# A change to a kernel

A Trainium2 kernel in raw Bass. Each change is traced through the code before it is run; then its result is given, and at the end why.

## The inputs

From the reference program:

~~~python
D_MODEL = 1024
BATCH = 1
SEQ = 256
DEPTH = 2
N_A_LAYERS = DEPTH // 2
N_B_LAYERS = DEPTH - N_A_LAYERS
D_FF = 2816
CHUNK = 128
GMLP_HALF = 2 * D_MODEL
GMLP_GROUPS = 16
GMLP_GROUP_DIM = GMLP_HALF // GMLP_GROUPS
N_HEADS = 8
QK_NOPE = 128
QK_ROPE = 64
V_DIM = 128
KV_RANK = 256
Q_RANK = 512
Q_BLOCK = 128
ROPE_THETA = 10000.0
RMS_EPS = 1e-6
LN_EPS = 1e-5
NEG_INF = -1e30
DEPTH_2 = 1
RET_HEADS = 4
RET_DK = 64
RET_DV = 128
RET_QK = RET_HEADS * RET_DK
RET_V = RET_HEADS * RET_DV
FOX_HEADS = 8
FOX_DH = 64
FOX_W = FOX_HEADS * FOX_DH
D_FF_2 = -(-8 * D_MODEL // (3 * 256)) * 256
ROPE_BASE = 10000.0
EPS = 1e-6
IN_SIZES = (RET_QK, RET_QK, RET_V, RET_V, FOX_W, FOX_W, FOX_W, FOX_HEADS, D_MODEL, D_MODEL)
IN_COLS = sum(IN_SIZES)
_drawn_inputs = setup_inputs
def setup_inputs(seed=0):
    out = dict(first_inputs(seed))
    for name, value in second_inputs(seed + 1).items():
        if name != "x":
            out[name + "_2"] = value
    return out
def setup_inputs(seed=0):
    import zlib
    import numpy as np
    out = dict(_drawn_inputs(seed))
    spreads = {}
    factors = {'ffn_post_g': 3.545,
     'mix_pre_g': 2.775,
     'gmlp_ln_g': 6.568,
     'gmlp_ln_b': 6.641,
     'gmlp_b_s': 4.179,
     'kv_norm_g': 4.416,
     'kv_a_norm_g': 4.601,
     'mla_q_norm_g': 8.0,
     'g_mix_2': 6.411,
     'g_ret_norm_2': 8.0,
     'g_fox_q_2': 8.0,
     'g_fox_k_2': 8.0,
     'g_ffn_2': 7.154}
    for name, (base, spread) in spreads.items():
        noise = np.random.default_rng([zlib.crc32(name.encode()), seed]).standard_normal(out[name].shape)
        drawn = base * np.exp(spread * noise) if base else spread * noise
        out[name] = __import__('jax').numpy.asarray(drawn.astype(out[name].dtype))
    for name, factor in factors.items():
        out[name] = (out[name] * factor).astype(out[name].dtype)
    return out
~~~

## The kernel

This version passes the check below. Parts that the changes do not touch are left out, as marked.

~~~python
from contextlib import ExitStack
import math
import numpy as np
import concourse.bass as bass
from concourse import mybir
ALU = mybir.AluOpType
ACT = mybir.ActivationFunctionType
AX_X = mybir.AxisListType.X
F32 = mybir.dt.float32
F32R = mybir.dt.float32r
I32 = mybir.dt.int32
P = 128
BANK = 512
SLOTS = 6
# ... lines 15 to 36 left out
    half = rope // 2
# ... lines 38 to 47 left out
def build(nc, a, out):
    S, D = a["x"].shape[1:]
    TT = S // P
# ... lines 51 to 58 left out
    R_Q = a["mla_q_norm_g"].shape[1]
    ROPE = a["w_dkv"].shape[1] - R_KV
    H = 8
# ... lines 62 to 73 left out
    with ctx:
# ... lines 75 to 77 left out
        def sem(name):
            if name not in sems:
                sems[name] = ctx.enter_context(nc.semaphore(name))
            return sems[name]
# ... lines 82 to 95 left out
        half_neg = sb("half_neg", [P, 40])
# ... lines 97 to 101 left out
        ps = ctx.enter_context(nc.psum_tensor("ps", [P, 8, BANK], F32))
# ... lines 103 to 123 left out
        qlat = view(5248, TT, R_Q)
        qnt = view(6272, H, S)
# ... lines 126 to 128 left out
        p_sb = view(10880, 3, 3 * P)
        pt_sb = view(12032, 2, 3 * P)
# ... lines 131 to 174 left out
        def st(name, n=1):
            if name not in cols:
                cols[name] = (at[0], n)
                at[0] += n
                assert at[0] <= 400
            c, n = cols[name]
            return stat[:, c:c + n]
# ... lines 182 to 221 left out
        slot_used = [sem(f"slot_used{i}") for i in range(SLOTS)]
        W_OUT = [0, 1, 2, 3, 4, 5] + [2, 3, 4, 5, 0, 1] + [2, 3, 4, 5]
        DKV = [0, 1, 2, 3]
        UKV = [4, 5, 2, 3]
        DQ = [0, 1, 2, 3]
        UQ = [4, 5, 0, 1, 2, 3, 4, 5]
        WO = [0, 1, 4, 5, 2, 3, 4, 5]
        RET_O = [4, 5, 0, 1]
        FOX_O = [4, 5, 2, 3]
        OUT2 = [0, 1, 4, 5, 2, 3, 4, 5]
        MIX2 = [Z_GT, Z_QR, Z_QF, Z_KF, Z_VR, Z_VF, Z_AR, Z_AR + BANK, Z_AF, Z_AF + BANK]
        MIX2_BANK = [4, 6, 4, 6, 4, 6, 4, 4, 4, 4]
        FOX_TURN_BANK = ((0, 1), (6, 7))
        YR_BANK, YF_BANK = (2, 4), (0, 6)
        ROPE_BANK, NOPE_BANK = (6, 2), ((4, 5), (1, 3))
        block = ctx.enter_context(nc.Block())
        @block.sync
        def _(sp):
            use = [0] * SLOTS
            def take(s):
                use[s] += 1
                return use[s] - 1
            def load(s, n, first, second):
                if not (isinstance(n, int) and n == 0):
                    sp.wait_ge(lo_done[s], n)
                for dst, src in (first, second):
# ... lines 248 to 263 left out
            def ffn_rest(w_gate, w_up, w_down, between=(), following=None):
# ... lines 265 to 270 left out
                parts = len(between) + 1
                for part in range(parts):
# ... lines 273 to 277 left out
                    if part < len(between):
                        between[part]()
# ... lines 280 to 283 left out
                for f in range(2):
                    for half in range(2):
                        cut = slice(half * BANK, (half + 1) * BANK)
# ... lines 287 to 289 left out
            def ffn(w_gate, w_up, w_down, between=(), following=None):
                ffn_first(w_gate, w_up)
                ffn_rest(w_gate, w_up, w_down, between, following)
            def tile512(s, n, w, col):
                load(s, n, (pair(s)[:, 0, :], w[:, 2 * s, bass.ds(col, BANK)]),
                     (pair(s)[:, 1, :], w[:, 2 * s + 1, bass.ds(col, BANK)]))
            def wide(w, col0, tiles):
                base = list(use)
                with sp.Fori(0, tiles) as i:
                    for s in range(4):
                        tile512(s, i + base[s], w, i * BANK + col0)
# ... lines 301 to 343 left out
            wide(w_in, HALF + BANK, 1)
# ... lines 345 to 372 left out
            for i, s in enumerate(UQ):
                w = uq[:, i % 4, (i // 4) * 768:(i // 4 + 1) * 768]
                load(s, take(s), (raw[:, s, 0:384], w[:, 0:384]), (raw[:, s, 384:768], w[:, 384:768]))
            all_rows(WO, chunked(a["mla_w_o"][0]))
# ... lines 377 to 415 left out
            for t in range(TT):
                for half in range(2):
                    sp.wait_ge(sem("h_new"), 29 + 2 * t + half)
                    cut = slice(half * BANK, (half + 1) * BANK)
# ... lines 420 to 422 left out
        def _(pool):
# ... lines 424 to 428 left out
            step(nc.gpsimd.memset(half_neg[:], -0.5))
# ... lines 430 to 444 left out
        def _(act):
            use = [0] * SLOTS
            seen = {}
# ... lines 448 to 451 left out
            def high(s, n, gain=None, width=None, each=None):
                act.wait_ge(raw_in[s], n * 32 + 32)
                if not (isinstance(n, int) and n == 0):
                    act.wait_ge(slot_used[s], n)
# ... lines 456 to 464 left out
            def take(s):
                use[s] += 1
                return use[s] - 1
            def highs(slots, gain=None, width=None):
                for s in slots:
                    high(s, take(s), gain, width)
# ... lines 471 to 475 left out
            def tile0():
                act.wait_ge(sem("tile0_done"), count("tile0_done"))
            def ffn_first(name, pre):
# ... lines 479 to 485 left out
                act.wait_ge(slot_used[3], use[3])
                gated_tile(1, pre)
                more(3)
            def ffn_rest(name, pre, then=None):
                base, b = [n - 1 for n in use], seen.get("hid_full", 0)
                def turned_hidden(j):
                    act.wait_ge(sem("hid_full"), j + (b + 1))
                    nc.scalar.copy(hthi[:].rearrange("p c n -> p (c n)"), ps[:, 6, :]).then_inc(sem("ht_high"), 1)
                def turned_tile(t):
# ... lines 495 to 499 left out
                    for f in range(2 * t):
                        act.wait_ge(*latest(4 + f))
                        nc.scalar.copy(hthi[:, f, cut], ps[:, 6 + f, 0:P]).then_inc(sem("ht_high"), 1)
                turned_hidden(0)
                with act.Fori(1, NF - 1) as j:
                    for s in range(3):
                        high(s, j + base[s], name)
                    act.wait_ge(slot_used[3], j + base[3])
# ... lines 508 to 517 left out
                for f in range(2):
                    act.wait_ge(sem(f"end_in{f}"), 32 * n)
                    nc.scalar.copy(xhi[:, f, :], xraw[:, f, :]).then_inc(sem("x_high"), 1)
# ... lines 521 to 523 left out
                last = slot_used[3], use[3]
# ... lines 525 to 535 left out
            def latest(s):
                return slot_used[s], use[s]
            def squares(src, name, t, part):
                if sum_before[name]:
                    act.wait_ge(sem("sum_ready"), sum_before[name])
                nc.scalar.activation(sq_out[:, 0:src.shape[-1]] if part is None
                                     else sq_out[:, part * BANK:(part + 1) * BANK], src, ACT.Square,
# ... lines 543 to 547 left out
            def h_squares(name, t):
                count("h_new", 2)
                act.wait_ge(sem("h_new"), seen["h_new"])
                squares(h[:, t, :], f"{name}{t}", t, None)
            def flip_high(t, bank, at=0):
                act.wait_ge(sem("flip_full"), count("flip_full"))
                nc.scalar.copy(kthi[:, at:at + 4, t * P:(t + 1) * P], ps[:, bank, :].rearrange("p (c n) -> p c n", c=4)
                               ).then_inc(sem("flip_high"), 1)
            def after_ffn(post, pre, rest):
                acc_squares(post, 0, 0)
                tile0()
# ... lines 559 to 562 left out
                flip_high(0, 6)
                flip_high(0, 7, 4)
# ... lines 565 to 567 left out
                flip_high(1, 6)
                flip_high(1, 7, 4)
                h_squares(pre, 1)
            def after_rows(post, pre, done, then):
# ... lines 572 to 575 left out
                else:
                    acc_squares(post, 0, 0)
                    tile0()
# ... lines 579 to 581 left out
                flip_high(0, 6)
                if post:
                    acc_squares(post, 1, 0)
                flip_high(0, 7, 4)
# ... lines 586 to 589 left out
                nc.scalar.activation(st("table"), half_neg[:, 0:1], ACT.Silu)
                flip_high(1, 6)
                flip_high(1, 7, 4)
                h_squares(pre, 1)
            def wide(pairs, gain, root, func, dst, then, opening, between=None):
                base = list(use)
                def tile(i, par, more, first=False):
                    def evacuate(t):
                        return nc.scalar.activation(dst(t, i * 1024 + par * BANK), ps[:, 4 + 2 * par + t, :], func,
                                                    scale=st(f"r_{root}{t}"))
                    if first:
                        act.wait_ge(*rooted(root + "0"))
                        tile0()
# ... lines 603 to 607 left out
                    act.wait_ge(slot_used[3], i * 2 + (base[3] + par))
# ... lines 609 to 614 left out
                tile(0, 0, more(0, 0), opening)
                tile(0, 1, more(0, 1))
                if between:
                    between()
# ... lines 619 to 630 left out
            flip_high(0, 6)
            flip_high(0, 7, 4)
            act.wait_ge(sem("gcol_ready"), 1)
            highs([0, 1, 2, 3], "ffn00")
            act.wait_ge(sem("x_in1"), 16)
            squares(h[:, 1, :], "pre_ffn001", 1, None)
            flip_high(1, 6)
            flip_high(1, 7, 4)
            ffn_first("ffn00", "pre_ffn00")
            highs([4, 5])
# ... lines 641 to 646 left out
            def spatial_weights():
                for r in range(GROUPS // 4):
                    act.wait_ge(sem("wst_full"), r + 1)
                    nc.scalar.copy(wst[:, 4 * r:4 * r + 4, :].rearrange("p g t -> p (g t)"), ps[:, r, :]
                                   ).then_inc(sem("wst_ready"), 1)
            wide(4, "mix0", "pre_mix0", ACT.Gelu_apprx_tanh, lambda t, c: vu[:, t, bass.ds(c, BANK)], following(), True,
                 spatial_weights)
            highs([4, 5])
            for r in range(GROUPS // 2):
                act.wait_ge(sem("flip_full"), count("flip_full"))
                nc.scalar.copy(kthi[:, 2 * r:2 * r + 2, :].rearrange("p c n -> p (c n)"), ps[:, 6 + r % 2, :]
                               ).then_inc(sem("flip_high"), 1)
                if r >= 2 and r < 7:
                    highs(W_OUT[2 * r + 2:2 * r + 4])
# ... lines 661 to 663 left out
            highs([4, 5])
# ... lines 665 to 667 left out
            def ukv_high(i):
                high(UKV[i], take(UKV[i]), width=UNIT, each=gain_col["kva"] + i % 2)
# ... lines 670 to 674 left out
            tile0()
# ... lines 676 to 685 left out
            nc.scalar.copy(kthi[:, 8:10, :].rearrange("p c n -> p (c n)"), ps[:, 6, :]).then_inc(sem("flip_high"), 1)
            act.wait_ge(sem("krt_full"), 1)
            for e in range(2):
                own = slice(64 * e, 64 * e + 64)
                nc.scalar.copy(krt2[own, e, :], ps[own, 7, 0:S]).then_inc(sem("krt_ready"), 1)
# ... lines 691 to 697 left out
            for half in range(2):
                for b in range(2):
                    act.wait_ge(sem("knt_full"), 2 * half + b + 1)
                    nc.scalar.copy(knt[:, 4 * half + 2 * b:4 * half + 2 * b + 2, :].rearrange("p c n -> p (c n)"),
                                   ps[:, 4 + b, :]).then_inc(sem("knt_ready"), 1)
                if half == 0:
                    highs([4, 5])
# ... lines 705 to 707 left out
            after_ffn("post_ffn10", "pre_mix1", rest)
            def uq_high(i):
                high(UQ[i], take(UQ[i]), width=768, each=gain_col["q"] + i % 4)
            def q_out(t):
                act.wait_ge(*rooted(f"pre_mix1{t}"))
                nc.scalar.activation(qlat[:, t, :], ps[:, 4 + t, :], ACT.Copy,
                                     scale=st(f"r_pre_mix1{t}")).then_inc(sem("qlat_ready"), 1)
            def q_squares(t):
# ... lines 716 to 750 stand in the diff
                        for t in range(TT):
                            blk = probs[:, i % 3, 0:P] if t == 0 else probs[:, i % 3, P:3 * P]
# ... lines 753 to 758 stand in the diff
                                       ).then_inc(sem(kind + "_pt_ready"), 1)
                        if after:
                            after(i - 1)
            def outputs_high(i):
                act.wait_ge(sem("flip_full"), count("flip_full"))
                nc.scalar.copy(kthi[:, i:i + 2, :].rearrange("p c n -> p (c n)"), ps[:, 7, :]
# ... lines 765 to 779 stand in the diff
            ffn_first("ffn11", "pre_ffn11")
            highs([4, 5])
            rest = ffn_rest("ffn11", "pre_ffn11", following("mix2"))
            after_ffn("post_ffn11", "pre_mix2", rest)
            act.wait_ge(sem("f_gained"), 1)
            act.wait_ge(*latest(4))
            nc.scalar.copy(f_high_low[:, :, 0:8], raw[:, 4, 0:8 * KC].rearrange("p (c n) -> p c n", c=KC)
# ... lines 787 to 790 left out
            def mix2_out(n, t, func=ACT.Copy):
                return nc.scalar.activation(z[:, t, MIX2[n]:MIX2[n] + BANK], ps[:, MIX2_BANK[n] + t, :], func,
# ... lines 793 to 800 left out
            tile0()
# ... lines 802 to 808 left out
            for n in range(1, 4):
                for s in range(3):
                    more(s)
                if n == 3:
                    act.wait_ge(sem("logf_x"), 1)
                    nc.scalar.activation(logf[:, 1, :], logf[:, 1, :], ACT.Exp, scale=-1.0).then_inc(sem("logf_e"), 1)
# ... lines 815 to 817 left out
                for t in range(TT):
                    ins = mix2_out(n, t)
                    if n >= 2:
                        ins = nc.scalar.activation(fg[:, t, (n - 2) * BANK:(n - 1) * BANK], ps[:, MIX2_BANK[n] + t, :],
# ... lines 822 to 830 left out
            for r in range(2):
                act.wait_ge(sem("rqk_full"), r + 1)
                nc.scalar.copy(rqk_t[:, 2 * r:2 * r + 2, :].rearrange("p c n -> p (c n)"), ps[:, r, :]
# ... lines 834 to 851 left out
            nc.scalar.activation(st("table"), half_neg[:, 0:1], ACT.Exp)
            highs(RET_O[0:2])
            mix2_half(6, 0)
            fox_turned(1, 0, qpad)
            def fox_exp(i):
                act.wait_ge(sem("fox_max_ready"), i + 1)
                for t in range(TT):
                    blk = p2_sb[:, i % 3, 0:P] if t == 0 else p2_sb[:, i % 3, P:3 * P]
                    k = t * H + i
                    ins = nc.scalar.activation(blk, blk, ACT.Exp, bias=st(f"fox_nmax{i}", TT)[:, t:t + 1],
                                               accum_out=st("fox_sums", TT * H)[:, k:k + 1])
                ins.then_inc(sem("fox_exp_done"), 1)
            def fox_probs(i):
                act.wait_ge(sem("fox_pt_full"), i + 1)
                nc.scalar.copy(pt2_sb[:, i % 2, :], ps[:, 6, 0:3 * P]).then_inc(sem("fox_pt_ready"), 1)
            def flip_high_pair(c, bank):
                act.wait_ge(sem("flip_full"), count("flip_full"))
                nc.scalar.copy(kthi[:, c:c + 2, :].rearrange("p c n -> p (c n)"), ps[:, bank, :]
                               ).then_inc(sem("flip_high"), 1)
# ... lines 871 to 873 left out
            for i in range(H):
                if i >= 2:
                    fox_probs(i - 2)
                if i % 2 == 0:
# ... lines 878 to 885 left out
                    else:
                        highs(RET_O[2:3])
                        fox_exp(i)
                        highs(RET_O[3:4])
                        highs(FOX_O[2:3])
                        mix2_half(n, 1)
                        highs(FOX_O[3:4])
                else:
                    fox_exp(i)
                    if i == 1:
                        flip_high(0, 2, 8)
                        flip_high(1, 3, 8)
# ... lines 898 to 900 left out
            highs(FOX_O[0:1])
# ... lines 902 to 906 left out
            highs(FOX_O[1:2])
            sigmoid(Z_AF, 0)
            flip_high_pair(14, 6)
            highs(OUT2[0:2])
            sigmoid(Z_AF, 1)
            highs(OUT2[2:4])
            count("tile0_done")
            flip_high(0, 4)
            flip_high(0, 5, 4)
            flip_high(1, 6)
            flip_high(1, 7, 4)
            highs(OUT2[4:6])
            highs(OUT2[6:8])
            after_rows(None, "pre_ffn2", None, following("ffn2"))
            ffn_first("ffn2", "pre_ffn2")
            highs([4, 5])
            ffn_rest("ffn2", "pre_ffn2")
        @block.vector
        def _(dve):
            use = [0] * SLOTS
            seen = {}
            own = [0]
            def count(name, by=1):
                seen[name] = seen.get(name, 0) + by
                return seen[name]
# ... lines 932 to 938 left out
            def low(s, n, gain=None, width=None, each=None):
                dve.wait_ge(hi_done[s], n + 1)
                if gain is not None:
                    for c in range(2):
                        cut, k = slice(c * BANK, c * BANK + (width or BANK)), gain_col[gain] + 2 * s + c
                        ins = nc.vector.scalar_tensor_tensor(out=wlo[:, s, cut], in0=raw[:, s, cut], scalar=gcol[:, k:k + 1],
                                                             in1=f32(whi[:, s, cut]), op0=ALU.mult, op1=ALU.subtract)
                elif each is not None:
                    ins = nc.vector.scalar_tensor_tensor(out=wlo[:, s, 0:width], in0=raw[:, s, 0:width],
                                                         scalar=gcol[:, each:each + 1], in1=f32(whi[:, s, 0:width]),
                                                         op0=ALU.mult, op1=ALU.subtract)
                else:
                    w = slice(0, width or UNIT)
                    ins = nc.vector.tensor_tensor(wlo[:, s, w], raw[:, s, w], f32(whi[:, s, w]), ALU.subtract)
                ins.then_inc(lo_done[s], 1)
            def take(s):
                use[s] += 1
                return use[s] - 1
            def lows(slots, gain=None, width=None):
                for s in slots:
                    low(s, take(s), gain, width)
            def following(gain=None, width=None):
                return lambda s: low(s, take(s), gain, width)
# ... lines 962 to 1040 left out
            def tile0():
                dve.wait_ge(sem("tile0_done"), count("tile0_done"))
            def flip_low(t, bank, at=0):
                dve.wait_ge(sem("flip_high"), count("flip_high"))
                cut = slice(t * P, (t + 1) * P)
                nc.vector.tensor_tensor(ktlo[:, at:at + 4, cut], ps[:, bank, :].rearrange("p (c n) -> p c n", c=4),
                                        f32(kthi[:, at:at + 4, cut]), ALU.subtract).then_inc(sem("kt_ready"), 1)
            def flip_low_pair(c, bank):
                dve.wait_ge(sem("flip_high"), count("flip_high"))
                nc.vector.tensor_tensor(ktlo[:, c:c + 2, :].rearrange("p c n -> p (c n)"), ps[:, bank, :],
                                        f32(kthi[:, c:c + 2, :]).rearrange("p c n -> p (c n)"), ALU.subtract
                                        ).then_inc(sem("kt_ready"), 1)
# ... lines 1053 to 1066 left out
            def after_rows(post, k, done, then):
                def renewed(t):
                    if post:
                        renew(post, t)
                    else:
                        for half in range(2):
                            cut = slice(half * BANK, (half + 1) * BANK)
# ... lines 1074 to 1081 left out
                else:
                    tile0()
                renewed(0)
                then(2)
                flip_low(0, 6)
                then(3)
                flip_low(0, 7, 4)
# ... lines 1089 to 1094 left out
                flip_low(1, 6)
                flip_low(1, 7, 4)
# ... lines 1097 to 1150 left out
            flip_low(0, 6)
            flip_low(0, 7, 4)
            lows([0, 1, 2, 3], "ffn00")
            flip_low(1, 6)
            flip_low(1, 7, 4)
            ffn_first("ffn00", "pre_ffn00")
            lows([4, 5])
# ... lines 1158 to 1163 left out
            V_TILES = HALF // BANK
            for k in range(2 * V_TILES):
                if k + 1 < 2 * V_TILES:
                    lows([0, 1, 2, 3], "mix0")
                else:
                    lows([0, 1, 2, 3])
                if k < V_TILES:
                    dve.wait_ge(sem("wide_read"), 2 + k + 1)
                    for t in range(TT):
                        mark(nc.vector.bn_stats(st("bn", 48)[:, (4 * t + k) * 6:(4 * t + k) * 6 + 6],
                                                v_sb[:, t, k * BANK:(k + 1) * BANK]))
# ... lines 1175 to 1202 left out
            for r in range(GROUPS // 2):
# ... lines 1204 to 1206 left out
                if r == 0:
                    lows([4, 5])
                if r >= 2 and r < 7:
                    lows(W_OUT[2 * r + 2:2 * r + 4])
# ... lines 1211 to 1213 left out
            lows([4, 5])
# ... lines 1215 to 1219 left out
            def ukv_low(i):
                low(UKV[i], take(UKV[i]), width=UNIT, each=gain_col["kva"] + i % 2)
# ... lines 1222 to 1251 left out
            for half in range(2):
                dve.wait_ge(*v_done[half])
                nc.vector.tensor_copy(v_mla[:, :, half * 512:(half + 1) * 512], ps[:, 6:8, :]).then_inc(sem("v_read"), 1)
                if half == 0:
                    lows([4, 5])
            more(2)
            more(3)
            rest = ffn_rest("ffn10", "pre_kv", following("mix1"))
            after_ffn("post_ffn10", 3, rest)
            def uq_low(i):
                low(UQ[i], take(UQ[i]), width=768, each=gain_col["q"] + i % 4)
            uq_low(0)
# ... lines 1264 to 1271 stand in the diff
            def rotate_queries(half):
                dve.wait_ge(sem("qrope_full"), half + 1)
                for t in range(TT):
                    rotate(qrope[:, t, 4 * half:4 * half + 4, :],
                           ps[:, ROPE_BANK[half], t * 256:t * 256 + 256].rearrange("p (h r) -> p h r", h=4),
                           rcos[:, t, :], rsin[:, t, :], 4, rope_t)
                settle()
# ... lines 1279 to 1282 left out
            def mask_max(kind, i, bank, dst):
                mx = st(f"{kind}_mx{i % 2}", TT)
# ... lines 1285 to 1288 left out
                ins.then_inc(sem(kind + "_masked"), 1)
                dve.wait_ge(sem(kind + "_masked"), i + 1)
                return mx
            def softmax(kind, probs, after):
                def masked(i):
                    dve.wait_ge(sem(kind + "_scores_full"), i + 1)
                    if i >= 3:
                        dve.wait_ge(sem(kind + "_pt_full"), i - 2)
                    mx = mask_max(kind, i, 4 + i % 2, probs[:, i % 3, :])
                    nc.vector.tensor_tensor(st(f"{kind}_nmax{i}", TT), mx, st("q_nscale", TT), ALU.mult
                                            ).then_inc(sem(kind + "_max_ready"), 1)
                def normed(i):
                    dve.wait_ge(sem(kind + "_exp_done"), i + 1)
                    rcp = st(f"{kind}_rcp{i % 2}", TT)
                    mark(nc.vector.reciprocal(rcp, st(f"{kind}_sum{i % 2}", TT)))
                    settle()
                    nc.vector.tensor_scalar(probs[:, i % 3, 0:P], probs[:, i % 3, 0:P], rcp[:, 0:1], None, ALU.mult)
                    nc.vector.tensor_scalar(probs[:, i % 3, P:3 * P], probs[:, i % 3, P:3 * P], rcp[:, 1:2], None,
                                            ALU.mult).then_inc(sem(kind + "_p_ready"), 1)
                masked(0)
                for i in range(H):
                    if i + 1 < H:
                        masked(i + 1)
                    normed(i)
                    if i >= 1:
                        after(i - 1)
                after(H - 1)
# ... lines 1316 to 1324 stand in the diff
            dve.wait_ge(sem("mask_in"), 16)
            dve.wait_ge(*rooted("q0"))
            dve.wait_ge(*rooted("q1"))
            for t in range(TT):
                mark(nc.vector.tensor_scalar(st("q_scale", TT)[:, t:t + 1], st(f"r_q{t}"), MLA_SCALE, None, ALU.mult))
                mark(nc.vector.tensor_scalar(st("q_nscale", TT)[:, t:t + 1], st(f"r_q{t}"), -MLA_SCALE, None, ALU.mult))
            settle()
            softmax("mla", p_sb, between_heads)
            flip_low_pair(H - 2, 7)
            done = latest(WO[-1])
            after_rows("post_mix1", 4, done, following("ffn11"))
            ffn_first("ffn11", "pre_ffn11")
            lows([4, 5])
# ... lines 1338 to 1349 left out
            lows([0, 1, 2, 3], "mix2")
            lows([0, 1, 2, 3], "mix2")
# ... lines 1352 to 1358 left out
            lows([0, 1, 2, 3], "mix2")
# ... lines 1360 to 1378 left out
            lows([0, 1, 2], "mix2")
# ... lines 1380 to 1383 left out
            lows([3], "mix2")
# ... lines 1385 to 1414 left out
            lows([0, 1, 2, 3], "mix2")
# ... lines 1416 to 1428 left out
            lows([0, 1, 2, 3], "mix2")
# ... lines 1430 to 1449 left out
            lows(RET_O[0:2])
# ... lines 1451 to 1470 left out
            for i in range(H):
# ... lines 1472 to 1481 left out
                if i in (0, 2, 4):
                    lows([0, 1, 2, 3], "mix2")
                if i == 1:
                    flip_low(0, 2, 8)
                    flip_low(1, 3, 8)
                if i == 6:
                    lows(RET_O[2:4])
                    yr_done = latest(RET_O[3])
                    lows(FOX_O[2:4])
            fox_out(0)
            lows(FOX_O[0:1])
            flip_low_pair(12, 0)
            lows(FOX_O[1:2])
# ... lines 1495 to 1497 left out
            lows(OUT2[0:2])
# ... lines 1499 to 1503 left out
            for t in range(TT):
                zf = z[:, t, Z_AF:Z_AF + D]
                if t == 0:
                    tile0()
# ... lines 1508 to 1514 left out
                if t == 0:
                    lows(OUT2[2:4])
                    flip_low(0, 4)
                    flip_low(0, 5, 4)
            flip_low(1, 6)
            flip_low(1, 7, 4)
            lows(OUT2[4:6])
            lows(OUT2[6:8])
# ... lines 1523 to 1525 left out
            lows([4, 5])
            ffn_rest("ffn2", "pre_ffn2")
            for t, done in enumerate(((sem("tile0_done"), count("tile0_done")), (sem("down_done"), 5))):
                for half in range(2):
# ... lines 1530 to 1533 left out
                    cut = slice(half * BANK, (half + 1) * BANK)
# ... lines 1535 to 1537 left out
        def _(pe):
            use = [0] * SLOTS
            seen = {}
            def count(name, by=1):
                seen[name] = seen.get(name, 0) + by
                return seen[name]
# ... lines 1544 to 1554 left out
            def made(s, n):
                pe.wait_ge(lo_done[s], n + 1)
            def take(s):
                use[s] += 1
                return use[s] - 1
# ... lines 1560 to 1563 left out
            def flip(t, src, banks=(6, 7), ready=None):
                for b, bank in enumerate(banks):
                    if ready:
                        ready(b)
                    turn(bank, lambda c: src(4 * b + c, t)).then_inc(sem("flip_full"), 1)
                    count("kt_ready")
            def flip_h(k, t):
# ... lines 1571 to 1574 left out
                        pe.wait_ge(sem(f"x_in{t}"), 16)
                flip(t, lambda c, t: h[:, t, c * P:(c + 1) * P], ready=renewed)
            def tile_product(n_of, bank=4):
                for s in range(4):
                    made(s, n_of(s))
                    for c in range(2):
                        k = 2 * s + c
                        for t in range(TT):
# ... lines 1583 to 1589 stand in the diff
                        made(s, n_of(s))
                        if s % 2 == 0:
# ... lines 1592 to 1597 stand in the diff
                            ins = product(ps[:, 4 + t, 0:width], kt(kc, t), rhs, kc == 0, kc == KC - 1)
                        if t:
                            ins.then_inc(slot_used[s], 1)
                    if t == 0:
                        ins.then_inc(sem("tile0_done"), 1)
            def row_half(s, c, t, half, first, last):
                rhs = slot(s, lambda x: x[:, half * BANK:(half + 1) * BANK])
                return product(ps[:, 2 * t + half, :], kt(c, t), rhs, first, last)
            def row_chunk(s, c, t, first, last):
                for half in range(2):
                    ins = row_half(s, c, t, half, first, last)
                return ins
            def row_unit(slots, c, last):
                s = slots[c]
                made(s, take(s))
                for t in range(TT):
                    ins = row_chunk(s, c, t, c == 0, last)
                ins.then_inc(slot_used[s], 1)
            def end_rows(slots, chunks, k, turned=0):
                tail = range(chunks - 4, chunks)
                for t in range(TT):
                    for c in tail[:2]:
                        if t == 0:
                            made(slots[c], take(slots[c]))
                        ins = row_chunk(slots[c], c, t, c == 0, False)
                        if t:
                            ins.then_inc(slot_used[slots[c]], 1)
                    for half in range(2):
                        for c in tail[2:]:
                            if t == 0 and half == 0:
                                made(slots[c], take(slots[c]))
                                if turned:
                                    pe.wait_ge(sem("kt_ready"), turned)
# ... lines 1631 to 1633 left out
                            if t and half:
                                ins.then_inc(slot_used[slots[c]], 1)
# ... lines 1636 to 1643 left out
            def ffn_first(k):
                opening(k, lambda s: use[s])
                for s in range(4):
                    take(s)
            def ffn_rest(following=None):
                b, b_ht = seen.get("hid_ready", 0), seen.get("ht_low", 0)
# ... lines 1650 to 1655 left out
                def down_half(f, t, half, first=False):
                    rhs = slot(4 + f, lambda x: x[:, half * BANK:(half + 1) * BANK])
# ... lines 1658 to 1662 left out
                def down(j, first=False):
                    pe.wait_ge(sem("ht_low"), j + (b_ht + 1))
                    for f in range(2):
                        made(4 + f, j + base[4 + f])
                        for t in range(TT):
                            ins = down_chunk(f, t, first)
                        ins.then_inc(slot_used[4 + f], 1)
                def gate_up(j, t):
                    for s in range(4):
                        made(s, j + base[s])
                        for c in range(2):
                            k = 2 * s + c
                            ins = product(ps[:, 4 + t, :], kt(k, t), slot(s, lambda x: x[:, c * BANK:(c + 1) * BANK]),
                                          k == 0, k == KC - 1)
                        if t:
                            ins.then_inc(slot_used[s], 1)
# ... lines 1679 to 1690 left out
                def last_half(t, half):
                    cut = slice(half * BANK, (half + 1) * BANK)
# ... lines 1693 to 1699 left out
                for f in range(2):
                    made(4 + f, last - 1 + base[4 + f])
# ... lines 1702 to 1713 left out
                for f in range(2):
                    down_chunk(f, 1).then_inc(slot_used[4 + f], 1)
# ... lines 1716 to 1724 left out
            def wide(pairs, k=None, between=None):
                base, b = list(use), seen.get("wide_read", 0)
                def tile(i, par, first=False):
                    pe.wait_ge(sem("wide_read"), i * 2 + (b + par + 1))
                    if first:
                        opening(k, lambda s: base[s])
# ... lines 1731 to 1734 left out
                if between:
                    between()
# ... lines 1737 to 1766 left out
            def gmlp_out(r):
                pe.wait_ge(sem("kt_ready"), kt_base + r + 1)
                for c in (2 * r, 2 * r + 1):
                    s = W_OUT[c]
                    made(s, take(s))
                    for t in range(TT):
                        ins = row_chunk(s, c, t, c == 0, False)
                    ins.then_inc(slot_used[s], 1)
            spatial(0)
            spatial(1)
            kt_base = seen["kt_ready"]
            for r in range(GROUPS // 2):
                pe.wait_ge(sem("mixed"), r + 1)
                if r >= 2:
                    pe.wait_ge(sem("kt_ready"), kt_base + r - 1)
# ... lines 1782 to 1790 left out
            pe.wait_ge(sem("kt_ready"), kt_base + GROUPS // 2 - 1)
            count("kt_ready", GROUPS // 2)
# ... lines 1793 to 1795 left out
            opening(3, lambda s: use[s], width=R_KV + ROPE)
# ... lines 1797 to 1811 left out
            pe.wait_ge(sem("kt_ready"), count("kt_ready"))
            pe.wait_ge(sem("krt_ready"), 4)
            pe.wait_ge(sem("hid_ready"), seen["hid_ready"] + TT)
            for half in range(2):
                units = UKV[2 * half:2 * half + 2]
                for s in units:
                    made(s, take(s))
# ... lines 1819 to 1828 left out
                    pe.wait_ge(sem("v_read"), 1)
                for t in range(TT):
                    for c, s in enumerate(units):
                        ins = product(ps[:, 6 + t, :], kt(8 + c, t),
                                      slot(s, lambda x: x.rearrange("p (h n) -> p h n", h=4)[:, :, P:2 * P]), c == 0, c == 1)
                        if t == TT - 1:
                            ins.then_inc(slot_used[s], 1)
# ... lines 1836 to 1867 stand in the diff
                    for t in range(TT):
                        at_ = 4 * half + 2 * c
                        ins = nc.tensor.transpose(ps[:, 0, c * S + t * P:c * S + t * P + P],
                                                  qrope[:, t, at_:at_ + 2, :].rearrange("p h r -> p (h r)"), ident[:])
# ... lines 1872 to 1879 stand in the diff
                    if i >= 1:
                        pe.wait_ge(sem(kind + "_pt_ready"), i)
                    turn(6, lambda b: probs[:, i % 3, b * P:(b + 1) * P], 3).then_inc(sem(kind + "_pt_full"), 1)
                for i in range(H + 3):
                    if i < H:
                        if i >= 2:
                            pe.wait_ge(sem(kind + "_masked"), i - 1)
                        scores(i).then_inc(sem(kind + "_scores_full"), 1)
                    if 2 <= i < H + 2:
                        turn_probs(i - 2)
                    filler(i)
                    if i >= 3:
                        pe.wait_ge(sem(kind + "_pt_ready"), i - 2)
# ... lines 1893 to 1900 stand in the diff
                    keys, q = slice(0, (t + 1) * P), slice(t * P, (t + 1) * P)
                    nc.tensor.matmul(dst, qnt[:, i, q], knt[:, i, keys], start=True, stop=False)
                    ins = nc.tensor.matmul(dst, qrt[:, i // 2, q], krt2[:, i % 2, keys], start=False, stop=True)
                return ins
            def mla_output(i, pt):
                at_ = (i % 2) * S
                bank, v = 7, v_mla[:, :, i * P:(i + 1) * P]
                if i % 2 == 0 and i:
                    pe.wait_ge(sem("kt_ready"), kt_mla + i // 2)
                nc.tensor.matmul(ps[:, bank, at_:at_ + S], v[:, 0, :], pt[:, 0:S], start=True, stop=False)
# ... lines 1911 to 1929 stand in the diff
            ffn_first(5)
            ffn_rest(6)
            opening(6, lambda s: use[s])
            for s in range(4):
                take(s)
            def mix2_tile(n):
                if n >= 2:
# ... lines 1937 to 1940 left out
            def mix2_half(n, t):
                pe.wait_ge(sem("mix_read"), 2 * (n - (2 if n < 7 else 1)) + t + 1)
                for s in range(4):
                    made(s, use[s])
                    for c in range(2):
                        k = 2 * s + c
                        ins = product(ps[:, MIX2_BANK[n] + t, :], kt(k, t), slot(s, lambda x: x[:, c * BANK:(c + 1) * BANK]),
                                      k == 0, k == KC - 1)
                    if t:
                        ins.then_inc(slot_used[s], 1)
# ... lines 1951 to 1955 left out
            made(4, take(4))
# ... lines 1957 to 1966 left out
            ins.then_inc(slot_used[4], 1)
# ... lines 1968 to 2052 left out
            def rows_into(bank, s, c, k, t):
                for half in range(2):
                    rhs = slot(s, lambda x: x[:, half * BANK:(half + 1) * BANK])
                    ins = product(ps[:, bank[t] + half, :], kt(k + c, t), rhs, c == 0, c == 3)
                return ins
            def ret_rows(c):
                s = RET_O[c]
                made(s, take(s))
                for t in range(TT):
                    ins = rows_into(YR_BANK, s, c, 8, t)
                ins.then_inc(slot_used[s], 1)
            def flip_fox(half, bank):
# ... lines 2065 to 2069 left out
                count("kt_ready")
            def fox_filler(i):
                if i == 1:
                    for t in range(TT):
                        pe.wait_ge(sem("ro_ready"), t + 1)
                        flip(t, lambda c, t: ro_t[:, t, c * P:(c + 1) * P], (2 + t,))
                if i < 7:
                    mix2_half(6 + (i + 1) // 2, (i + 1) % 2)
                if i == 7:
                    pe.wait_ge(sem("kt_ready"), seen["kt_ready"])
# ... lines 2080 to 2091 left out
            def flip_merged(t):
                pe.wait_ge(sem("merged"), t + 1)
                flip(t, lambda c, t: fg[:, t, c * P:(c + 1) * P], (4 + 2 * t, 5 + 2 * t))
            fox_kt = seen["kt_ready"]
            for t in range(TT):
                for c in range(4):
                    if t == 0:
                        made(FOX_O[c], take(FOX_O[c]))
                        if c % 2 == 0:
                            pe.wait_ge(sem("kt_ready"), fox_kt - 1 + c // 2)
# ... lines 2102 to 2104 left out
                    if t:
                        ins.then_inc(slot_used[FOX_O[c]], 1)
                if t == 0:
                    ins.then_inc(sem("tile0_done"), 1)
            for t in range(TT):
                pe.wait_ge(sem("kt_ready"), fox_kt + 2 * t + 1)
                for c in range(4):
                    if t == 0:
                        made(OUT2[c], take(OUT2[c]))
                        if c == 2:
                            flip_merged(1)
                    ins = row_chunk(OUT2[c], c, t, c == 0, False)
                    if t:
                        ins.then_inc(slot_used[OUT2[c]], 1)
            pe.wait_ge(sem("kt_ready"), fox_kt + 4)
# ... lines 2120 to 2137 left out
~~~

## The check

Each version is built for the chip and then run in the instruction-level simulator with its race detector on. The run must end, and the outputs must be finite and agree with the reference within bounds. A version can fail by a data race, a semaphore race, a deadlock, NaN or inf, wrong values, a read of memory that it has not written, or a refusal by the build. The simulator fills memory that was never written with NaN and refuses most reads of bytes that still belong to an earlier tile.

## Change 1, to the kernel above

~~~diff
--- before.py
+++ after.py
@@ -716,35 +716,39 @@
                 act.wait_ge(sem("qlat_ready"), t + 1)
                 squares(qlat[:, t, :], f"q{t}", t, None)
             dq_done = latest(DQ[-1])
+            tile0()
+            q_out(0)
             uq_high(0)
             uq_high(1)
-            tile0()
-            q_out(0)
             q_squares(0)
             uq_high(2)
-            uq_high(3)
+            flip_high(0, 6)
             act.wait_ge(*dq_done)
             q_out(1)
-            flip_high(0, 6)
+            uq_high(3)
             flip_high(1, 7)
             q_squares(1)
             uq_high(4)
             uq_high(5)
-            def queries_out(half):
-                act.wait_ge(slot_used[UQ[4 * half + 3]], q_uses[half])
-                for b in range(2):
-                    nc.scalar.copy(qnt[:, 4 * half + 2 * b:4 * half + 2 * b + 2, :].rearrange("p c n -> p (c n)"),
-                                   ps[:, NOPE_BANK[half][b], :]).then_inc(sem("qnt_ready"), 1)
+            def queries_out(half, b):
+                if b == 0:
+                    act.wait_ge(sem("qnope_full"), half + 1)
+                else:
+                    act.wait_ge(slot_used[UQ[4 * half + 3]], q_uses[half])
+                nc.scalar.copy(qnt[:, 4 * half + 2 * b:4 * half + 2 * b + 2, :].rearrange("p c n -> p (c n)"),
+                               ps[:, NOPE_BANK[half][b], :]).then_inc(sem("qnt_ready"), 1)
             q_uses = [use[UQ[3]], use[UQ[7]] + 1]
-            queries_out(0)
+            queries_out(0, 0)
+            nc.scalar.activation(st("table"), half_neg[:, 0:1], ACT.Exp)
             def queries_turned(r):
                 act.wait_ge(sem("qrt_full"), r + 1)
                 nc.scalar.copy(qrt[:, 2 * r:2 * r + 2, :].rearrange("p c n -> p (c n)"), ps[:, 0, :]
                                ).then_inc(sem("qrt_ready"), 1)
             queries_turned(0)
+            queries_out(0, 1)
             uq_high(6)
             uq_high(7)
-            def exponentials(kind, scale_of, probs, turned_probs, sums_of, after=None):
+            def exponentials(kind, scale_of, probs, turned_probs, sums_of, after=None, between=None):
                 for i in range(H + 1):
                     if i < H:
                         act.wait_ge(sem(kind + "_max_ready"), i + 1)
@@ -753,6 +757,8 @@
                             ins = nc.scalar.activation(blk, blk, ACT.Exp, bias=st(f"{kind}_nmax{i}", TT)[:, t:t + 1],
                                                        scale=scale_of(t), accum_out=sums_of(i, t))
                         ins.then_inc(sem(kind + "_exp_done"), 1)
+                        if between:
+                            between(i)
                     if i >= 1:
                         act.wait_ge(sem(kind + "_pt_full"), i)
                         nc.scalar.copy(turned_probs[:, (i - 1) % 2, :], ps[:, 6, 0:3 * P]
@@ -765,15 +771,19 @@
                                ).then_inc(sem("flip_high"), 1)
             def between_heads(i):
                 if i == 1:
-                    queries_out(1)
+                    queries_out(1, 0)
                     queries_turned(1)
-                if i in (2, 3, 4):
-                    highs(WO[2 * i - 4:2 * i - 2])
+                    highs(WO[0:2])
                 if i in (2, 4, 6):
                     outputs_high(i - 2)
+                if i in (3, 4):
+                    highs(WO[2 * i - 4:2 * i - 2])
                 if i == H - 1:
                     highs(WO[6:8])
-            exponentials("mla", lambda t: st("q_scale", TT)[:, t:t + 1], p_sb, pt_sb, lambda i, t: st(f"mla_sum{i % 2}", TT)[:, t:t + 1], between_heads)
+            def last_queries(i):
+                if i == 4:
+                    queries_out(1, 1)
+            exponentials("mla", lambda t: st("q_scale", TT)[:, t:t + 1], p_sb, pt_sb, lambda i, t: st(f"mla_sum{i % 2}", TT)[:, t:t + 1], between_heads, last_queries)
             outputs_high(H - 2)
             done = latest(WO[-1])
             after_rows("post_mix1", "pre_ffn11", done, following("ffn11"))
@@ -1264,8 +1274,8 @@
             uq_low(1)
             count("tile0_done")
             uq_low(2)
+            flip_low(0, 6)
             uq_low(3)
-            flip_low(0, 6)
             flip_low(1, 7)
             uq_low(4)
             uq_low(5)
@@ -1316,9 +1326,11 @@
             def between_heads(i):
                 if i == 0:
                     rotate_queries(1)
+                if i == 1:
+                    lows(WO[0:2])
                 if i in (2, 4, 6):
                     flip_low_pair(i - 2, 7)
-                if i in (2, 3, 4):
+                if i in (3, 4):
                     lows(WO[2 * i - 4:2 * i - 2])
                 if i == H - 1:
                     lows(WO[6:8])
@@ -1583,7 +1595,7 @@
                             rhs = slot(s, lambda x: x[:, c * BANK:(c + 1) * BANK])
                             ins = product(ps[:, bank + t, :], kt(k, t), rhs, k == 0, k == KC - 1)
                     ins.then_inc(slot_used[s], 1)
-            def opening(k, n_of, width=BANK):
+            def opening(k, n_of, width=BANK, between=None):
                 base = seen["kt_ready"] - 2
                 for t in range(TT):
                     for s in range(4):
@@ -1592,6 +1604,8 @@
                             pe.wait_ge(sem("kt_ready"), base + 2 * t + s // 2 + 1)
                         if t == 0 and s == 3:
                             flip_h(k, 1)
+                        if t and s == 3 and between:
+                            between()
                         for c in range(2):
                             kc = 2 * s + c
                             rhs = slot(s, lambda x: x[:, c * BANK:c * BANK + width])
@@ -1836,32 +1850,39 @@
             pe.wait_ge(sem("knt_ready"), 4)
             pe.wait_ge(sem("v_read"), 2)
             ffn_rest(4)
-            opening(4, lambda s: use[s])
+            def flip_latent(t):
+                pe.wait_ge(sem("qlat_ready"), t + 1)
+                flip(t, lambda c, t: qlat[:, t, c * P:(c + 1) * P], (6 + t,))
+            opening(4, lambda s: use[s], between=lambda: flip_latent(0))
             for s in range(4):
                 take(s)
-            for t in range(TT):
-                pe.wait_ge(sem("qlat_ready"), t + 1)
-                flip(t, lambda c, t: qlat[:, t, c * P:(c + 1) * P], (6 + t,))
-            pe.wait_ge(sem("kt_ready"), seen["kt_ready"])
+            flip_latent(1)
+            latent_kt = seen["kt_ready"] - 2
             def q_rope(half):
                 units = UQ[4 * half:4 * half + 4]
                 for s in units:
                     made(s, take(s))
                 for t in range(TT):
+                    if half == 0:
+                        pe.wait_ge(sem("kt_ready"), latent_kt + t + 1)
                     for c, s in enumerate(units):
                         ins = product(ps[:, ROPE_BANK[half], t * 4 * ROPE:(t + 1) * 4 * ROPE], kt(c, t),
                                       slot(s, lambda x: x[:, 0:4 * QW].rearrange("p (h n) -> p h n", h=4)[:, :, P:QW]),
                                       c == 0, c == 3)
                 ins.then_inc(sem("qrope_full"), 1)
-            def q_nope(half, b):
+            def q_nope(half, b, between=None):
                 units = UQ[4 * half:4 * half + 4]
                 for e in range(2):
                     at_ = (2 * b + e) * QW
+                    if e and between:
+                        between()
                     for c, s in enumerate(units):
                         ins = product(ps[:, NOPE_BANK[half][b], e * S:(e + 1) * S], slot(s, lambda x: x[:, at_:at_ + P]), kt(c),
                                       c == 0, c == 3)
                         if b and e:
                             ins.then_inc(slot_used[s], 1)
+                if b == 0:
+                    ins.then_inc(sem("qnope_full"), 1)
             def turn_queries(half):
                 pe.wait_ge(sem("qrope_ready"), half + 1)
                 for c in range(2):
@@ -1872,8 +1893,7 @@
                 ins.then_inc(sem("qrt_full"), 1)
             q_rope(0)
             q_nope(0, 0)
-            q_nope(0, 1)
-            turn_queries(0)
+            q_nope(0, 1, lambda: turn_queries(0))
             def attention(kind, scores, output, probs, probs_ready, turned_probs, filler):
                 def turn_probs(i):
                     pe.wait_ge(sem(probs_ready), i + 1)
@@ -1893,8 +1913,9 @@
                         output(i - 3, turned_probs[:, (i - 3) % 2, :])
             def mla_scores(i):
                 bank = ps[:, 4 + i % 2, :]
+                if i % 2 == 0:
+                    pe.wait_ge(sem("qnt_ready"), i // 2 + 1)
                 if i == 4:
-                    pe.wait_ge(sem("qnt_ready"), 4)
                     pe.wait_ge(sem("qrt_ready"), 2)
                 for t in range(TT):
                     dst = bank[:, 0:P] if t == 0 else bank[:, P:3 * P]
@@ -1911,19 +1932,28 @@
                 ins = nc.tensor.matmul(ps[:, bank, at_ + P:at_ + S], v[:, 1, :], pt[:, S:3 * P], start=False, stop=True)
                 if i % 2:
                     ins.then_inc(sem("flip_full"), 1)
-            pe.wait_ge(sem("qnt_ready"), 2)
             pe.wait_ge(sem("qrt_ready"), 1)
             kt_mla = seen["kt_ready"]
             def mla_out(i):
                 if i == 1:
                     q_rope(1)
-                if 2 <= i < 4:
-                    q_nope(1, i - 2)
+                if i == 2:
+                    q_nope(1, 0)
                 if i == 3:
                     turn_queries(1)
-                if 6 <= i < 10:
-                    pe.wait_ge(sem("kt_ready"), kt_mla + (i - 6) // 2 + 1)
-                    row_unit(WO, i - 6, False)
+                if i == 4:
+                    q_nope(1, 1)
+                if i == 5:
+                    pe.wait_ge(sem("qnt_ready"), 4)
+                if 5 <= i < 8:
+                    pe.wait_ge(sem("kt_ready"), kt_mla + (i - 5) // 2 + 1)
+                    row_unit(WO, i - 5, False)
+                if i == 8:
+                    pe.wait_ge(sem("kt_ready"), kt_mla + 2)
+                    made(WO[3], take(WO[3]))
+                    row_chunk(WO[3], 3, 0, False, False)
+                if i == 9:
+                    row_chunk(WO[3], 3, 1, False, False).then_inc(slot_used[WO[3]], 1)
             attention("mla", mla_scores, mla_output, p_sb, "mla_p_ready", pt_sb, mla_out)
             pe.wait_ge(sem("kt_ready"), count("kt_ready", H // 2) - 1)
             end_rows(WO, H, 5, seen["kt_ready"])
~~~

### Trace

1. Hunks in diff order.
   - ACT, opening of the query part: `tile0()` and `q_out(0)` move ahead of `uq_high(0)`. `flip_high(0, 6)` moves ahead of `q_out(1)`, and `uq_high(3)` moves after it.
   - ACT: `queries_out` is split per bank `b`. The `b == 0` copy waits on the new `qnope_full`. A table activation (Exp) is added. `queries_turned(0)` now stands before `queries_out(0, 1)`.
   - ACT `exponentials`: new hook `between`. `between_heads` and `last_queries` redistribute `queries_out(1, *)` and `highs(WO...)`.
   - DVE: `flip_low(0, 6)` before `uq_low(3)`; `lows(WO[0:2])` at head 1.
   - PE `opening`: hook at t=1, s=3, used for `flip_latent(0)`, bank 6.
   - PE `q_rope`: waits on `kt_ready` per tile. `q_nope` gets a hook and `qnope_full`. `turn_queries(0)` sits inside `q_nope(0, 1)`.
   - PE `mla_scores`: waits `qnt_ready` at even heads. The wait for `qnt_ready` 2 before attention is removed.
   - PE `mla_out`: new schedule of fillers and WO rows.

2. Does `flip_latent(0)` overwrite bank 6 while the previous flip is still read? In `opening`, t=1, s=2 waits `kt_ready` at base + 2 + 1 + 1 = base+4. That is the DVE read of the last of the two banks, and DVE followed ACT through `flip_high`. The hook at s=3 comes after it. The copy then writes `kthi[:, 0:4, 0:128]`, while the remaining t=1 products read columns 128 to 255 only. The t=0 products precede the transposes, and the Trainium skill's TensorE page states that matmuls complete in program order. Closed.

3. Can that hook hang? It waits `qlat_ready` 1, given by `q_out(0)`, which needs `tile0_done`, incremented at the end of t=0. `uq_high(2)`, slot 0, needs the t=1 release of slot 0, issued before the hook. `dq_done` needs s=3 of t=1, which follows once `q_out(0)` is done. DVE takes `uq_low(2)`, `flip_low(0, 6)`, `uq_low(3)`, in the order in which ACT makes highs 2, flip 0 and high 3. No cycle.

4. `q_rope(0)` writes bank 6. At t=0 it waits `latent_kt + 1`, the increment of `flip_low(0, 6)`, so both readers of bank 6 have finished. At t=1 it waits `latent_kt + 2`, which covers the second tile. `q_nope(0, 0)` writes bank 4 and `q_nope(0, 1)` bank 5; `q_out(0)` and `q_out(1)` stand on ACT before `flip_high(1, 7)`, which feeds that value. Closed.

5. Does `turn_queries(0)` inside `q_nope(0, 1)` hang or break a group? It comes at e=1, after the e=0 group in bank 5 has closed, and it writes bank 0. The next start flag in bank 5 clears bits and not data, as the skill's PSUM page says, so e=0 survives. It waits `qrope_ready` 1. ACT's `uq_high(6)` already followed `queries_turned(0)` in the earlier version, so the DVE rotation cannot stand behind `uq_low(6)`. No cycle here.

6. `queries_out` values: q_uses[0] is use[1] after UQ[3], and q_uses[1] is use[5]+1 for UQ[7]. `qnope_full` rises to 1 at `q_nope(0, 0)` and 2 at `q_nope(1, 0)`, matching half+1. `qnt_ready` counts 1 for heads 0,1 (bank 4), 2 for heads 2,3 (bank 5), 3 for heads 4,5 (bank 1), 4 for heads 6,7 (bank 3). The even-head wait i//2+1 gives 1, 2, 3, 4, so the qnt contents are written before each head reads them.

7. The same wait also has to protect the banks that scores write: `bank = ps[:, 4 + i % 2, :]`. Head 0 writes bank 4, and waits `qnt_ready` 1, the copy out of bank 4. Head 1 writes bank 5, with no `qnt_ready` wait since 1 is odd. Who still reads bank 5? `queries_out(0, 1)` copies `ps[:, NOPE_BANK[0][1], :]`, with `NOPE_BANK[0] = (4, 5)`, so all of bank 5 goes to `qnt[:, 2:4, :]`.

8. Question: does any other wait put that ACT copy before the head 1 matmuls? PE's sequence is `q_nope(0, 1)`, `qrt_ready` 1, `mla_scores(0)` with `qnt_ready` 1, `filler(0)` (nothing), then trip i=1. In trip 1 the `masked` wait needs i >= 2, so it is absent, and `mla_scores(1)` starts. ACT's sequence is `queries_out(0, 0)`, table, `queries_turned(0)`, `queries_out(0, 1)`. The value `qrt_ready` 1 is given by `queries_turned(0)`, before the bank 5 copy, and `qnt_ready` 1 even earlier. The value 2, the only one that the bank 5 copy gives, is first awaited at head 2.

9. The reverse direction also fails: ACT waits only `slot_used[1]`, incremented at the end of `q_nope(0, 1)`, and PE goes straight on from there. The removed line `pe.wait_ge(sem("qnt_ready"), 2)` would have ordered the copy before head 1. A PE write and an ACT read of bank 5, on all quadrants, are thus unordered. The skill's PSUM page describes this pair on one bank and quadrant as a collision, with colliding reads returning wrong data.

10. Second half: `queries_out(1, 0)` runs after exp 2 and needs filler 2. `queries_turned(1)` needs filler 3. Head 4 waits for values 3 and 2, both reachable. `queries_out(1, 1)` after exp 4 needs filler 4. Filler 5 waits `qnt_ready` 4 before rows touch banks 0 to 3, so banks 1 and 3 have been read. `highs(WO[2:4])`, slots 4 and 5, follows `last_queries(4)`. Filler 7 waits `kt_mla + 2`, from output 3 at trip 6. No hang.

11. Row units: trips 5, 6, 7 take WO 0 to 2, and trips 8 and 9 split WO 3 by tile with one release at the end. Required pairs are (5-5)//2+1=1, 1, 2, then 2. The totals match those before.

12. Weighing: the schedule has no cycle and its values look consistent. The one open place is bank 5 between the second queries copy and the scores of head 1. No semaphore orders it, so the forecast is a data race reported there, ahead of any effect on values.

Verdict before the run: it fails with a data race (chance of passing: 4 in 100).

### Result

The version failed with a data race.

~~~text
PsumBankConflict: PSUM bank conflict (core 0): Activation READ(ps) and the earlier PE WRITE(ps) both use PSUM bank 5, partitions 0-31, and nothing orders them: the earlier instruction is PE instruction #3496 and engine Activation is only synchronized with PE instructions through #3488.
Prior Instruction I-6827 :  PE Matmult out=[dt.float32@ps_set+2688:[[4096, 128], [1, 256]]] in=[dt.float32@arena_set+13056:[[16384, 128], [1, 256]], dt.float32@arena_set+9472:[[16384, 128], [1, 128]]] start_tensor_calc=False stop_tensor_calc=True tile_size=(128, 128) tile_position=(0, 0)  update:S[mla_scores_full]++1
Current Instruction I-2557 : ACT TensorCopy wait:S[slot_used1]>=46 out=[dt.float32@arena_set+6784:[[16384, 128], [1, 512]]] in=[dt.float32@ps_set+2560:[[4096, 128], [1, 512]]]  update:S[qnt_ready]++1
~~~

## Trying a fix

Steps 7 to 9 found this fault. The PE write with `mla_scores_full` is head 1, tile 1: offset 2688 is 2560 + 128, in bank 5. The Activation read with `slot_used1` >= 46 is `queries_out(0, 1)`. Head 1 needs `qnt_ready` 2; head 0 can keep 1.

~~~diff
--- before.py
+++ after.py
@@ -1916,4 +1916,6 @@
                 if i % 2 == 0:
                     pe.wait_ge(sem("qnt_ready"), i // 2 + 1)
+                if i == 1:
+                    pe.wait_ge(sem("qnt_ready"), 2)
                 if i == 4:
                     pe.wait_ge(sem("qrt_ready"), 2)
~~~

The second `qnt_ready` increment ends the bank 5 copy, so all head 1 writes follow it. ACT reaches that copy after `qrt_full` 1 and the end of `q_nope(0, 1)`, both issued by PE before head 0, so no cycle arises. Banks 1 and 3 are covered by `qnt_ready` 4 at filler 5. The remaining risk is a fault elsewhere in the new schedule, in left-out lines, that the first message hid. Chance of passing: 88 in 100.

The patched version passed the check.

The pass confirms that head 1's wait for `qnt_ready` 2 orders the reported pair and adds no hang in the simulator; the patched version was not run on a chip. The patch cures the fault. It gives up the overlap of head 1's scores with the bank 5 copy, while head 0 may still overlap it. Head 2's wait for 2 is now redundant. No hunk was tested alone.

## Why change 1 failed

The deciding rule stands in the Trainium skill's PSUM page: two engines that use one bank and quadrant need an order between them, whether or not their values depend on each other. Before the change, the single wait for `qnt_ready` 2 ahead of attention gave that order for both banks 4 and 5.

A chip could meet this fault (not run): that page reports collision errors and wrong read data, and scores could replace queries before they are copied.

The trace in hindsight. The forecast was right, and by the real cause. Steps 7 to 9 decided it, and they hold. The recount of `base+4`, the `qnt_ready` values 1 to 4, and the row waits 1, 1, 2, 2 agrees with the code.

Step 5 leans on unprinted vector lines for where the first rotation stands; the wait that step 2 uses in `opening` stands under the printed `if s % 2 == 0:`. The patched version keeps these schedules and adds one wait on PE, so its pass supports the no-hang findings of steps 3, 5 and 10 in the simulator only.

To carry over. When one wait for a full count is split into per-use waits on smaller counts, check not only that each reader's data is ready but also that each write into a reused PSUM bank still follows the copy that empties it.
